# A change to a kernel

A Trainium2 kernel in raw Bass. Each change is traced through the code before it is run; then its result is given, and at the end why.

## The inputs

From the reference program:

~~~python
D_MODEL = 1024
BATCH = 1
SEQ = 256
DEPTH = 1
CHUNK = 64
PLE_DIM = 256
BRANCH_WIDTH = D_MODEL // 2
N_BRANCH = 4
SG_BLOCK = 128
SG_GROUPS = 4
SG_WIDTH = BRANCH_WIDTH
GLA_HEADS = 4
GLA_DK = 64
GLA_DV = BRANCH_WIDTH // GLA_HEADS
GLA_RANK = 16
GLA_TAU = 16.0
ATT_HEADS = 8
ATT_HD = BRANCH_WIDTH // ATT_HEADS
ATT_BAND = 9
MAX_REL = 256
REL_TABLE = CHUNK + MAX_REL
CONV_WIDTH = BRANCH_WIDTH
CONV_K = 31
D_FF = 4 * D_MODEL
EPS = 1e-6
NEG_INF = -1e30
IN_SPLITS = (SG_WIDTH, SG_WIDTH,
             GLA_HEADS * GLA_DK, GLA_HEADS * GLA_DK, GLA_HEADS * GLA_DV, GLA_HEADS * GLA_DV, GLA_RANK,
             ATT_HEADS * ATT_HD, ATT_HEADS * ATT_HD, ATT_HEADS * ATT_HD,
             CONV_WIDTH, CONV_WIDTH)
IN_COLS = 2 * SG_WIDTH + 2 * GLA_HEADS * GLA_DK + 2 * GLA_HEADS * GLA_DV + GLA_RANK + 3 * ATT_HEADS * ATT_HD + 2 * CONV_WIDTH
M_HEADS = 4
M_HEAD_DIM = 128
M_WIDTH = M_HEADS * M_HEAD_DIM
M_CONV = 4
M_CHUNK = 64
A_HEADS = 8
A_HEAD_DIM = 64
N_MOD = 6
def setup_inputs(seed=0):
    out = dict(first_inputs(seed))
    for name, value in second_inputs(seed + 1).items():
        if name != "x":
            out[name + "_2"] = value
    return out
def setup_inputs(seed=0):
    import zlib
    import numpy as np
    out = dict(_drawn_inputs(seed))
    spreads = {}
    factors = {'sg_ln_g': 4.262,
     'sg_ln_b': 8.0,
     'gla_b_a': 4.42,
     'gla_norm_g': 3.788,
     'conv_dw_b': 4.11,
     'conv_ln_g': 3.356,
     'conv_ln_b': 8.0,
     'b_gate': 8.0,
     'norm3_g': 8.0,
     'b_ple_gate': 8.0,
     'ada_b_2': 2.75,
     'norm1_g_2': 8.0,
     'norm2_g_2': 8.0,
     'normf_g_2': 26.611,
     'conv_b_2': 175.21,
     'm_norm_g_2': 31.552}
    for name, (base, spread) in spreads.items():
        noise = np.random.default_rng([zlib.crc32(name.encode()), seed]).standard_normal(out[name].shape)
        drawn = base * np.exp(spread * noise) if base else spread * noise
        out[name] = jnp.asarray(drawn.astype(out[name].dtype))
    for name, factor in factors.items():
        out[name] = (out[name] * factor).astype(out[name].dtype)
    return out
~~~

## The kernel

This version passes the check below. Parts that the changes do not touch are left out, as marked.

~~~python
from contextlib import ExitStack
import numpy as np
import concourse.bass as bass
from concourse import mybir
F32 = mybir.dt.float32
F32R = mybir.dt.float32r
I32 = mybir.dt.int32
ALU = mybir.AluOpType
ACT = mybir.ActivationFunctionType
AXX = mybir.AxisListType.X
D = 1024
T = 256
# ... lines 13 to 95 left out
    off, at = {}, 0
# ... lines 97 to 145 left out
BETWEEN = {40: 3, 68: 7, 183: 5}
STEPS = {
    "r1": ([3], [4], [3, 5]),
# ... lines 149 to 165 stand in the diff
    "A": ([185], [180, 181, 183, 187], [179, 180, 182, 186]),
    "final": ([], [199, 205, 211, 215], []),
    "ifg": ([186, 188], [182, 185, 187, 189], [182, 183, 188]),
# ... lines 169 to 190 left out
    def up(self, *name, by=1):
        self.n += by
        for each in (name if isinstance(name[0], tuple) else (name,)):
            self.value[each] = self.n
        return self.h, by
    def at(self, *name):
        return self.h, self.value[name] if self.fixed else 0
# ... lines 198 to 202 left out
    def wait_ge(self, h, value):
        if self.seen.get(h.name, 0) < value:
            self.seen[h.name] = value
            self.engine.wait_ge(h, value)
# ... lines 207 to 211 left out
def build(nc, A, out):
# ... lines 213 to 218 left out
    for name, after in STEPS.items():
        for of, each in zip(steps, after if isinstance(after, tuple) else (after,) * 3):
# ... lines 221 to 228 left out
    with ctx:
        def sb(name, shape, dt=F32, c=ctx):
            return c.enter_context(nc.sbuf_tensor(name, shape, dt))
        every = []
        def signals(names):
            of = [Signal(ctx.enter_context(nc.semaphore(name))) for name in names.split()]
            every.extend(of)
            return of
        raw = sb("raw", [128, NRAW, SLAB * 128])
        whi = sb("whi", [128, NHL, SLAB * 128], F32R)
        wlo = sb("wlo", [128, NHL, SLAB * 128], F32R)
# ... lines 240 to 245 stand in the diff
        mod = sb("mod", [128, 48])
        modg = sb("modg", [128, 24])
        shb = sb("shb", [128, 8])
        spare = sb("spare", [128, 1])[:, :]
        sb("gap0", [128, 16])
        Ahi = sb("Ahi", [128, KD, T], F32R)
        Alo = sb("Alo", [128, KD, T], F32R)
        t512 = [sb(f"t512_{i}", [128, 512]) for i in range(2)]
        nrm = sb("nrm", [128, 5 * T])
        acc, aw, std = nrm[:, 0:T], nrm[:, T:2 * T], nrm[:, 2 * T:3 * T]
        rbc, rbc2 = nrm[:, 3 * T:4 * T], nrm[:, 4 * T:5 * T]
        hv = [t512[i][:, j * T:(j + 1) * T] for i in range(2) for j in range(2)]
        banks = [ctx.enter_context(nc.psum_tensor(f"bank{i}", [128, 512], F32)) for i in range(8)]
        p1 = ExitStack()
        s1 = lambda name, shape, dt=F32: sb(name, shape, dt, p1)
        p1t = ExitStack()
        Ghi = sb("Ghi", [128, 8, 272], F32R, p1t)
        p1t.close()
# ... lines 264 to 274 left out
        Yhi = [s1(f"Yhi{i}", [128, 4, T], F32R) for i in range(3)]
        Ylo = [s1(f"Ylo{i}", [128, 4, T], F32R) for i in range(3)]
        St = s1("St", [128, 4, 2, 128])
        Zhi, Zlo = (Yhi[1], Yhi[2]), (Ylo[1], Ylo[2])
# ... lines 279 to 288 left out
        ypad = s1("ypad", [128, 4, 30 + T])
        cv = s1("cv", [128, 4, T])
        cg = s1("cg", [128, 4, T])
# ... lines 292 to 297 stand in the diff
        p1.close()
        p2 = ExitStack()
        s2 = lambda name, shape, dt=F32: sb(name, shape, dt, p2)
        Fhi = s2("Fhi", [128, 32, T], F32R)
        Flo = s2("Flo", [128, 32, T], F32R)
        Bhi = s2("Bhi", [128, 2, T], F32R)
        arows = s2("arows", [128, 4, 768])
        s2("gap8", [128, 16])
        aacc = s2("aacc", [128, 768])
        csil = s2("csil", [128, NADA])
        s2("gap2", [128, 2048 - 768 - NADA - 16])
# ... lines 309 to 314 stand in the diff
        g2 = modg[:, 16:24]
        araw = arows[:, :, :].rearrange("p a c -> p (a c)").rearrange("p (b e) -> p b e", b=3)
        aw2 = nrm[:, 0:2 * T]
        xb_ = Fhi[:, :, :].rearrange("p a t -> p (a t)")[:, 0:24 * T].rearrange("p (h k t) -> p h k t", h=2, k=8)
        hib, lob = xb_[:, 0, :, 0:T + 2], xb_[:, 1, :, 0:T + 2]
        p3 = ExitStack()
        s3 = lambda name, shape, dt=F32: sb(name, shape, dt, p3)
        Mhi, Mlo = s3("Mhi", [128, 8, T], F32R), s3("Mlo", [128, 8, T], F32R)
# ... lines 323 to 330 stand in the diff
        ifg = s3("ifg", [128, T])
        ift = s3("ift", [128, 2, 8])
        lf = s3("lf", [128, 2, 4])
        bcum = s3("bcum", [128, 2, 4])
        rcol = s3("rcol", [128, 2, 4])
        a8 = s3("a8", [128, 8, T])
        a8r0 = s3("a8r0", [128, 2, T])
        s3("gap5", [128, 64])
        av2 = s3("av2", [128, 2, 512])
        nhi = s3("nhi", [128, 2, T], F32R)
        nlo = s3("nlo", [128, 2, T], F32R)
        rc2 = s3("rc2", [128, 2, 128])
        rrow = s3("rrow", [128, T], F32R)
        pick = s3("pick", [128, 4], F32R)
        s3("gap4", [128, 120])
        Wt = s3("Wt", [128, 2, 384])
        Wp = s3("Wp", [128, 2, 384])
        mst = s3("mst", [128, 2, 16])
        s3("gap6", [128, 96])
        P3 = s3("P3", [128, 2, 2, 384])
# ... lines 351 to 369 left out
        Uhi = sb("Uhi", [128, NF2, T], F32R, p4)
        Ulo = sb("Ulo", [128, NF2, T], F32R, p4)
        sg_ = sb("sg_", [128, 2, 512], F32, p4)
        p4.close()
# ... lines 374 to 384 left out
        raw_in = signals(" ".join(f"raw{i}" for i in range(NRAW)))
        x_in = signals("x0 x1 x2")
        ar_in = signals("ar0 ar1 ar2 ar3")
        g1_in, cols_in, mats_in, bc1_in, sgw_in, wa2_in, tb_in, c_in, pos_in, pT_in, bc2_in, bg_in, stored = signals(
# ... lines 389 to 395 stand in the diff
        x4_m, x4_s, x4_v = signals("x4_m x4_s x4_v")
        ga_s, ga_v = signals("gain_s gain_v")
        ah_s, ah_v = signals("ahead_s ahead_v")
        xf_s, xf_v, xu_m, xu_s, xu_v = signals("xf_s xf_v xu_m xu_s xu_v")
        emb_s, emb_v, emb_m = signals("emb_s emb_v emb_m")
        conv_v, conv_s, conv_pe = signals("conv_v conv_s conv_pe")
        sg_v, sg_s, sg_pe = signals("sg_v sg_s sg_pe")
        gla_v, gla_s, gla_pe = signals("gla_v gla_s gla_pe")
        att_v, att_s, att_pe = signals("att_v att_s att_pe")
        att2_v, att2_s, att2_pe = signals("att2_v att2_s att2_pe")
        gate_s, merge_v, merge_s = signals("gate_s merge_v merge_s")
        res_v, trig_v, trig_s = signals("res_v trig_v trig_s")
        ada_v, ada_s, ada_pe, red_v, mod_v, mod_s = signals("ada_v ada_s ada_pe red_v mod_v mod_s")
        r2_v, aw_v, aw_pe, aw_s, rb_v = signals("r2_v aw_v aw_pe aw_s rb_v")
        shift_s, shift_v, mqk_v, mqk_s = signals("shift_s shift_v mqk_v mqk_s")
        fin_v, fin_s, ifg_v, ifg_s, ifg_pe = signals("fin_v fin_s ifg_v ifg_s ifg_pe")
        ml_v, ml_s, ml_pe, rope_v = signals("ml_v ml_s ml_pe rope_v")
        turn_in = signals("turn0 turn1")
        mo_s, gab_s, merge2_v, merge2_s = signals("mo_s gab_s merge2_v merge2_s")
# ... lines 415 to 428 left out
        def low(s):
# ... lines 430 to 433 left out
        def sync_program(sp):
            w = Waiting(sp)
            def load_slab(s):
                if s >= NRAW:
                    w.wait_ge(*hi.at(s - NRAW))
                    w.wait_ge(*low(s - NRAW))
                sp.dma_start(raw[:, s % NRAW, :], A["stream"][s]).then_inc(*raw_in[s % NRAW].up(s, by=16))
            def fetch(n):
                if n < NADA:
                    if n >= 4:
                        w.wait_ge(*ada_v.at(n - 4))
                    else:
                        w.wait_ge(*gla_s.at("hi", 3))
                        w.wait_ge(*gla_v.at("lo", 3))
                        w.wait_ge(*gla_pe.at("o", 1))
# ... lines 449 to 478 left out
            for name in NAMES:
                if name == "gt1":
                    w.wait_ge(*gla_pe.at("o", 1))
                    w.wait_ge(*gla_v.at("lo", 3))
# ... lines 483 to 520 left out
        def tensor_program(pe):
            w = Waiting(pe)
            def plain(b):
                pe.matmul(banks[b][:, 0:128], ones[:, :], mats[:, 0:128], start=True, stop=True)
            def between():
                for b in BETWEEN.values():
                    plain(b)
                    yield
            def total(tag, b):
# ... lines 530 to 535 stand in the diff
                for tt in range(2):
                    i = pe.matmul(banks[5][:, tt:tt + 1], t512[0][:, tt * 128:tt * 128 + 128], ones[:, 0:1],
                                  start=True, stop=True)
                i.then_inc(*summed.up("r1c"))
                pe.matmul(banks[3][:, 0:T], ones[:, :], t512[0][:, 0:T], start=True, stop=True
                          ).then_inc(*summed.up("r1"))
# ... lines 542 to 551 stand in the diff
                for tt in range(2):
                    w.wait_ge(*ga_s.at("rows", tt))
                    i = pe.transpose(banks[6][0:16, tt * 128:tt * 128 + 128], gat[:, tt, :], ident)
                i.then_inc(*gla_pe.up("ga"))
                yield
            def sg():
                for gp in range(2):
                    b = banks[(4, 7)[gp]]
                    w.wait_ge(*sgm_g.at("set"))
# ... lines 561 to 569 left out
            def gla():
# ... lines 571 to 575 left out
                i.then_inc(*gla_pe.up("z"))
                yield
                w.wait_ge(*mats_in.at("in"))
                w.wait_ge(*gla_v.at("la"))
                for tt in range(2):
                    i = pe.matmul(banks[5][:, tt * 256:(tt + 1) * 256], mat("U"), la[:, tt, :], start=True, stop=True)
                i.then_inc(*gla_pe.up("U"))
# ... lines 583 to 586 left out
                i.then_inc(*gla_pe.up("IND"))
                yield
                w.wait_ge(*drained("gv", 1))
                w.wait_ge(*gla_v.at("kd"))
                w.wait_ge(*gla_s.at("dec"))
                for c in range(4):
# ... lines 593 to 599 left out
                    i.then_inc(*gla_pe.up("c", c))
                yield
                w.wait_ge(*drained("gq", 0))
                w.wait_ge(*gla_v.at("state", 3))
                for pr in range(2):
                    for c in range(4):
                        at = slice(pr * 256 + c * 64, pr * 256 + c * 64 + 64)
                        for hf in range(2):
# ... lines 608 to 610 left out
                            if (pr, c) == (1, 3):
                                i.then_inc(*gla_pe.up("o", hf))
                yield
# ... lines 614 to 622 stand in the diff
                    for hf in range(2):
                        hs = slice(64 * hf, 64 * hf + 64)
                        b = banks[4 + hf]
# ... lines 626 to 629 left out
                        else:
                            w.wait_ge(*sg_v.at("add", 0, 1))
                            w.wait_ge(*gla_v.at("o", 1))
                        pe.matmul(b[:, 0:128], aq[hs, hp, 0:128], ak[hs, hp, 0:128], start=True, stop=True)
                        pe.matmul(b[:, 128:384], aq[hs, hp, 128:256], ak[hs, hp, 0:256], start=True, stop=True
                                  ).then_inc(*att_pe.up("s", hp, hf))
                    yield
                    for hf in range(2):
# ... lines 638 to 643 left out
                        i.then_inc(*att_pe.up("t", hp, hf))
# ... lines 645 to 648 left out
                    for hf in range(2):
# ... lines 650 to 654 left out
                        pe.matmul(o[:, 128:256], av[:, 1, h * 64:(h + 1) * 64], pt[:, 256:384], start=False,
                                  stop=True, skip_group_check=True).then_inc(*att_pe.up("o", hp, hf))
                    yield
            def sums():
# ... lines 659 to 661 left out
                for j in range(6):
                    i = pe.transpose(banks[6 + j // 4][:, j % 4 * 128:j % 4 * 128 + 128],
                                     aacc[:, j * 128:j * 128 + 128], ident)
# ... lines 665 to 671 stand in the diff
                pe.matmul(banks[6][:, 0:T], ones[:, :], aw2[:, 0:T], start=True, stop=True).then_inc(*aw_pe.up("aw"))
                yield
            def normed():
                w.wait_ge(*added.at("A", 4))
                w.wait_ge(*drained("mq1", 1))
                pe.matmul(banks[7][:, 0:T], ones[:, :], t512[0][:, 0:T], start=True, stop=True
                          ).then_inc(*summed.up("A"))
                yield
            def ifg_task():
# ... lines 681 to 685 left out
                pe.matmul(b[:, 4:8], ones[:, :], lf[:, 0, :], start=False, stop=True).then_inc(*ifg_pe.up("b"))
# ... lines 687 to 692 left out
            def mlstm():
                for hp in range(2):
                    for i in range(2):
# ... lines 696 to 700 left out
                        pe.matmul(b[:, 0:T], pick[:, h:h + 1].broadcast_to([128, 128]), rrow[:, :], start=True, stop=True
                                  ).then_inc(*ml_pe.up("b", hp, i))
# ... lines 703 to 705 left out
                    for i in range(2):
# ... lines 707 to 710 left out
                        pe.matmul(b[:, 128:384], qh[:, 128:256], kh[:, 0:256], start=True, stop=True
                                  ).then_inc(*ml_pe.up("qk", hp, i))
                    yield
                    for i in range(2):
# ... lines 715 to 718 left out
                        t.then_inc(*ml_pe.up("t", hp, i))
                    yield
                    for i in range(2):
# ... lines 722 to 726 left out
                        pe.matmul(b[:, 128:256], mv[:, 1, vs], Wt[:, i, 256:384], start=False, stop=True,
                                  skip_group_check=True).then_inc(*ml_pe.up("h", hp, i))
                    yield
# ... lines 730 to 738 stand in the diff
                    w.wait_ge(*rope_v.at("done", hp // 2))
                    w.wait_ge(*rope_v.at("done", 2 + hp // 2))
                    for hf in range(2):
# ... lines 742 to 779 left out
            def ready(name, k):
# ... lines 781 to 788 left out
                if name == "br1":
                    w.wait_ge(*gla_s.at("hi", k))
# ... lines 791 to 981 left out
        def vector_program(v):
# ... lines 983 to 1010 left out
            def split_x(gain, rb, m_, s_, v_, hi_, lo_):
                for k in range(10):
# ... lines 1013 to 1017 left out
                    if k >= 2:
                        j = k - 2
                        w.wait_ge(*s_.at(j))
                        v.tensor_tensor(lo_(j), hv[j % 4], hi_(j).bitcast(F32), ALU.subtract).then_inc(*v_.up(j))
                    if k % 2:
                        yield
            def split_shifted(gain, shift, rb, m_, s_, v_):
                def rest(k):
                    w.wait_ge(*s_.at(k))
                    v.scalar_tensor_tensor(out=Alo[:, k, :], in0=hv[k % 4], scalar=shift(k),
                                           in1=Ahi[:, k, :].bitcast(F32), op0=ALU.add, op1=ALU.subtract
                                           ).then_inc(*v_.up(k))
# ... lines 1030 to 1048 left out
                rest(4)
                yield
                scaled(7)
                rest(5)
                yield
                rest(6)
                rest(7)
# ... lines 1056 to 1063 left out
                yield from split_x(lambda k: col("n1g", k), rbc, xa_m, xa_s, xa_v,
                                   lambda k: Ahi[:, k, :], lambda k: Alo[:, k, :])
            def flat2(n):
                return scr[:, n * 512:n * 512 + 512].rearrange("p (j t) -> p j t", j=2)
# ... lines 1068 to 1073 stand in the diff
                w.wait_ge(*cols_in.at("in"))
                for n in TAPS:
                    for j, ct in taps[:n]:
                        y, c, o = ypad[:, ct, j:j + T], col("cw", ct * 31 + j), cv[:, ct, :]
                        if j == 0:
                            w.wait_ge(*drained_v.at("ca", ct // 2))
                            v.tensor_scalar(o, y, c, col("cb", ct), ALU.mult, ALU.add).then_inc(*conv_v.up("tap", j, ct))
                        else:
                            w.wait_ge(*conv_v.at("tap", j - 1, ct))
                            v.scalar_tensor_tensor(out=o, in0=y, scalar=c, in1=o, op0=ALU.mult, op1=ALU.add
                                                   ).then_inc(*conv_v.up("tap", j, ct))
                    taps = taps[n:]
                    yield
                mu, rs = cg[:, 0, :], cg[:, 1, :]
                for ct in range(4):
                    w.wait_ge(*conv_v.at("tap", 30, ct))
# ... lines 1090 to 1095 stand in the diff
                    v.tensor_tensor(cv[:, ct, :], cv[:, ct, :], mu, ALU.subtract).then_inc(*conv_v.up("cent", ct))
                yield
                w.wait_ge(*conv_s.at("sq"))
# ... lines 1099 to 1104 stand in the diff
                for ct in range(4):
                    w.wait_ge(*conv_v.at("rs"))
                    v.tensor_tensor(cv[:, ct, :], cv[:, ct, :], rs, ALU.mult).then_inc(*conv_v.up("norm", ct))
                yield
                for ct in range(4):
                    w.wait_ge(*conv_s.at("hi", ct))
                    v.tensor_tensor(Ylo[0][:, ct, :], ypad[:, ct, 0:T], Yhi[0][:, ct, :].bitcast(F32), ALU.subtract
                                    ).then_inc(*conv_v.up("lo", ct))
                    yield
            def sg():
                x, minus = [vt[:, tt, :] for tt in range(2)], stat[:, 12:14]
                w.wait_ge(*drained_s.at("v", 1))
                v.tensor_scalar(minus, stat[:, 0:2], -1.0 / 512, None, ALU.mult).then_inc(*sg_v.up("mean"))
# ... lines 1118 to 1121 left out
                for tt in range(2):
                    w.wait_ge(*sg_v.at("mean"))
# ... lines 1124 to 1149 left out
            def ga():
                w.wait_ge(*gla_pe.at("ga"))
                v.tensor_copy(aT[0:16, :], banks[6][0:16, 0:T]).then_inc(*drained_v.up(("ga", 0)))
                yield
            def gla():
                w.wait_ge(*bc1_in.at("in"))
                w.wait_ge(*gla_pe.at("z"))
                for tt in range(2):
                    i = v.tensor_tensor(la[:, tt, :], banks[5][:, tt * 256:(tt + 1) * 256], bc1[:, 0:256], ALU.add)
                    i.then_inc(*gla_v.up("z", tt))
                yield
                w.wait_ge(*gla_s.at("abs"))
                w.wait_ge(*gla_v.at("z", 1))
                v.tensor_scalar(la[:, :, :], la[:, :, :], 0.0, None, ALU.min).then_inc(*gla_v.up("min"))
                yield
                w.wait_ge(*gla_v.at("min"))
                w.wait_ge(*gla_s.at("ln"))
                v.tensor_tensor(la[:, :, :], la[:, :, :], lb[:, :, :], ALU.subtract).then_inc(*gla_v.up("la"))
                yield
                w.wait_ge(*gla_s.at("x"))
                w.wait_ge(*drained("gk", 1))
                v.tensor_tensor(lb[:, :, :], lb[:, :, :], gk[:, :, :], ALU.mult).then_inc(*gla_v.up("kd"))
                yield
                for c in range(4):
                    b = banks[(5, 6, 7, 4)[c]]
                    w.wait_ge(*gla_pe.at("c", c))
                    if c:
                        w.wait_ge(*gla_s.at("dec"))
                        w.wait_ge(*gla_v.at("state", c - 1))
# ... lines 1179 to 1186 left out
                                                           in1=src, op0=ALU.mult, op1=ALU.add)
                    i.then_inc(*gla_v.up("state", c))
                    if c % 2:
# ... lines 1190 to 1195 stand in the diff
                    v.tensor_tensor(o, b[:, :], s, ALU.mult).then_inc(*gla_v.up("o", hf))
                    w.wait_ge(*gla_v.at("o", hf))
                    w.wait_ge(*drained("gr", 1))
                    for pr in range(2):
                        h = 2 * pr + hf
                        v.scalar_tensor_tensor(out=gr[:, h, :], in0=o[:, pr * 256:(pr + 1) * 256],
                                               scalar=col("glag", h), in1=gr[:, h, :], op0=ALU.mult, op1=ALU.mult
                                               ).then_inc(*gla_v.up("w", h))
                    yield
                    for pr in range(2):
                        h = 2 * pr + hf
                        w.wait_ge(*gla_s.at("hi", h))
                        v.tensor_tensor(Ylo[2][:, h, :], gr[:, h, :], Yhi[2][:, h, :].bitcast(F32), ALU.subtract
                                        ).then_inc(*gla_v.up("lo", h))
# ... lines 1210 to 1241 left out
            def att():
                w.wait_ge(*tbm_g.at("set"))
# ... lines 1244 to 1304 left out
            def sums():
# ... lines 1306 to 1316 left out
                for i, (sc, gn) in enumerate(((8, "m1g"), (32, "m2g"))):
# ... lines 1318 to 1324 left out
                yield
            def r2():
                fg = cols[:, COFF["fg"]:COFF["fg"] + 8]
# ... lines 1328 to 1333 stand in the diff
                w.wait_ge(*rstd.at("r2"))
                v.tensor_tensor(rbc2, rbc, rbc, ALU.mult).then_inc(*r2_v.up("sq"))
                yield
# ... lines 1337 to 1343 left out
            def normed():
                w.wait_ge(*sq.at("A", 1))
                v.tensor_tensor(t512[0][:, :], t512[0][:, :], t512[1][:, :], ALU.add).then_inc(*added.up("A", 1))
                yield
                for p in (2, 3):
                    w.wait_ge(*added.at("A", p - 1))
                    w.wait_ge(*sq.at("A", p))
                    v.tensor_tensor(t512[0][:, :], t512[0][:, :], t512[1][:, :], ALU.add).then_inc(*added.up("A", p))
                    if p == 3:
                        w.wait_ge(*added.at("A", p))
                        v.tensor_tensor(t512[0][:, 0:T], t512[0][:, 0:T], t512[0][:, T:2 * T], ALU.add
                                        ).then_inc(*added.up("A", 4))
# ... lines 1356 to 1377 left out
            def mconv():
                w.wait_ge(*mpad_g.at("set"))
# ... lines 1380 to 1414 left out
            def mlstm():
                sc = float(np.float32(128 ** -0.5))
                HF = range(2)
                def low(hp):
# ... lines 1419 to 1560 left out
                        v.tensor_tensor(aw2[:, 0:T], aw2[:, 0:T], aw2[:, T:2 * T], ALU.add).then_inc(*aw_v.up("sum"))
# ... lines 1562 to 1822 left out
        def scalar_program(a):
            w = Waiting(a)
            highs = set()
            def high_part(s):
# ... lines 1827 to 1832 left out
                if name := beside(s):
                    x, y = narrow(name, s, raw[:, s % NRAW, :], joined[name][0])
                    a.activation(y, x, ACT.Copy).then_inc(*hi.up(s))
                    return
                a.activation(whi[:, s % NHL, :], raw[:, s % NRAW, :], ACT.Copy).then_inc(*hi.up(s))
            def square(tag, p, t):
                a.activation(t, H[:, 2 * p:2 * p + 2, :], ACT.Square).then_inc(*sq.up((tag, p)))
            def square_root(tag, b):
                w.wait_ge(*cols_in.at("in"))
                w.wait_ge(*summed.at(tag))
                a.activation(std, banks[b][:, 0:T], ACT.Sqrt, scale=1.0 / D, bias=col("eps")).then_inc(*root.up(tag))
            def split_x(m_, s_, hi_):
                for k in range(8):
                    w.wait_ge(*m_.at(k))
                    a.activation(hi_(k), hv[k % 4], ACT.Copy).then_inc(*s_.up(k))
# ... lines 1848 to 1855 left out
            def r1():
                w.wait_ge(*cols_in.at("in"))
                w.wait_ge(*summed.at("r1c"))
# ... lines 1859 to 1864 left out
                    w.wait_ge(*mm.at("v", p))
                    a.activation(vt[:, p, :], main["v", p][:, :], ACT.Gelu_apprx_tanh, scale=stat[:, 10 + p:11 + p],
                                 accum_out=stat[:, p:p + 1]).then_inc(*drained_s.up(("v", p)))
# ... lines 1868 to 1879 stand in the diff
                             ).then_inc(*conv_s.up("sd"))
                yield
                for ct in range(4):
                    w.wait_ge(*conv_v.at("norm", ct))
                    a.activation(ypad[:, ct, 0:T], cv[:, ct, :], ACT.Silu, bias=col("clb", ct), scale=col("clg", ct)
                                 ).then_inc(*conv_s.up("z", ct))
                    w.wait_ge(*conv_s.at("z", ct))
                    a.activation(Yhi[0][:, ct, :], ypad[:, ct, 0:T], ACT.Copy).then_inc(*conv_s.up("hi", ct))
                    yield
            def sg():
                for tt in range(2):
                    w.wait_ge(*sg_v.at("mean"))
                    a.activation(scr[:, 512 * tt:512 * tt + 512], vt[:, tt, :], ACT.Square, bias=stat[:, 12 + tt:13 + tt],
                                 accum_out=stat[:, 2 + tt:3 + tt]).then_inc(*sg_s.up("sq", tt))
                w.wait_ge(*sg_s.at("sq", 1))
# ... lines 1895 to 1897 left out
                for gp in range(2):
                    w.wait_ge(*sg_v.at("mul", gp))
                    a.activation(flat(Yhi[0], gp), scr[:, gp * 512:(gp + 1) * 512], ACT.Copy
                                 ).then_inc(*sg_s.up("hi", gp))
                    yield
            def gla():
                w.wait_ge(*gla_v.at("z", 1))
                a.activation(lb[:, :, :], la[:, :, :], ACT.Abs).then_inc(*gla_s.up("abs"))
                yield
                w.wait_ge(*gla_s.at("abs"))
                a.activation(lb[:, :, :], lb[:, :, :], ACT.Exp, scale=-1.0).then_inc(*gla_s.up("exp"))
                yield
                w.wait_ge(*gla_s.at("exp"))
                a.activation(lb[:, :, :], lb[:, :, :], ACT.Ln, bias=1.0).then_inc(*gla_s.up("ln"))
                yield
                w.wait_ge(*gla_pe.at("U"))
                a.activation(lb[:, :, :], banks[5][:, :], ACT.Exp, scale=1.0 / 16).then_inc(*gla_s.up("x"))
                w.wait_ge(*gla_pe.at("IND"))
                a.activation(dec[:, :, :], banks[6][:, 0:8], ACT.Exp, scale=1.0 / 16).then_inc(*gla_s.up("dec"))
                yield
                for hf in range(2):
# ... lines 1919 to 1924 stand in the diff
                                 ).then_inc(*gla_s.up("root", hf))
                    yield
                    for pr in range(2):
                        h = 2 * pr + hf
                        w.wait_ge(*gla_v.at("w", h))
                        a.activation(Yhi[2][:, h, :], gr[:, h, :], ACT.Copy).then_inc(*gla_s.up("hi", h))
# ... lines 1931 to 1940 left out
            def turned(hp, bank0, buf, s_, pe_):
                for hf in range(2):
# ... lines 1943 to 1945 left out
                    a.activation(buf[hf][1], banks[bank0 + hf][:, 0:384], ACT.Copy).then_inc(*s_.up("p", hp, hf))
            def att():
                for hp in range(4):
# ... lines 1949 to 1952 left out
                    w.wait_ge(*att_pe.at("o", hp, 1))
                    a.activation(Yhi[1][:, hp, :], banks[3][:, 0:T], ACT.Copy).then_inc(*att_s.up("hi", hp))
                    yield
            def att2():
                for hp in range(4):
# ... lines 1958 to 1967 left out
                    a.activation(Yahi[:, hp, :], t, ACT.Copy).then_inc(*att2_s.up("hi", hp))
# ... lines 1969 to 1976 left out
                    yield
            def ada():
                w.wait_ge(*c_in.at("in"))
# ... lines 1980 to 1985 stand in the diff
                yield
            def xb():
                yield from split_shifted(lambda k: mod[:, k:k + 1], xb_m, xb_s)
            def x4():
                yield from split_shifted(lambda k: mod[:, 24 + k:25 + k], x4_m, x4_s)
            def emb():
                for p in range(4):
# ... lines 1993 to 1999 left out
                    i.then_inc(*sq.up("aw", p))
                    yield
            def normed():
# ... lines 2003 to 2006 left out
                for p in (2, 3):
                    w.wait_ge(*added.at("A", p - 1))
# ... lines 2009 to 2019 left out
            def ifg_task():
                w.wait_ge(*ifg_v.at("ift", 1))
                a.activation(lf[:, :, :], ift[:, :, 4:8], ACT.Abs).then_inc(*ifg_s.up("abs"))
                w.wait_ge(*ifg_s.at("abs"))
                a.activation(lf[:, :, :], lf[:, :, :], ACT.Exp, scale=-1.0).then_inc(*ifg_s.up("exp"))
# ... lines 2025 to 2031 stand in the diff
                yield
            def mlstm():
                for hp in range(2):
# ... lines 2035 to 2043 left out
                    for i in range(2):
                        w.wait_ge(*ml_pe.at("t", hp, i))
                        a.activation(Wt[:, i, :], banks[3 + i][:, 0:384], ACT.Copy).then_inc(*ml_s.up("p", hp, i))
                    yield
                    for i in range(2):
                        w.wait_ge(*ml_pe.at("h", hp, i))
                        a.activation(hsc[:, i, 0, :], banks[3 + i][:, 0:T], ACT.Square).then_inc(*ml_s.up("q", hp, i))
                    for i in range(2):
                        w.wait_ge(*ml_s.at("q", hp, i))
                        if hp:
                            w.wait_ge(*ml_pe.at("n", hp - 1, i))
                        a.activation(nhi[:, i, :], hsc[:, i, 0, :], ACT.Copy).then_inc(*ml_s.up("nhi", hp, i))
                    yield
                    for i in range(2):
                        w.wait_ge(*ml_pe.at("n", hp, i))
# ... lines 2059 to 2061 left out
                    for i in range(2):
                        h = 2 * hp + i
                        w.wait_ge(*ml_v.at("y", h))
                        a.activation(Ymhi[:, h, :], hsc[:, i, 1, :], ACT.Copy).then_inc(*ml_s.up("hi", h))
# ... lines 2066 to 2073 left out
            def mfin():
                for p in range(4):
# ... lines 2076 to 2080 left out
                    w.wait_ge(*mpad_g.at("set"))
# ... lines 2082 to 2258 left out
            def after(name):
# ... lines 2260 to 2264 left out
                if name == "ff1":
                    w.wait_ge(*pT_in.at("in"))
                    a.activation(Bhi[:, :, :], pT, ACT.Copy).then_inc(*emb_s.up("hi"))
                if name == "ple":
                    w.wait_ge(*rstd.at("r2"))
# ... lines 2270 to 2278 left out
                if name == "dz":
                    for h in range(2):
                        w.wait_ge(*summed.at("r5", h))
                        a.activation(std[:, h:h + 1], banks[3 + h][:, 0:1], ACT.Sqrt, scale=1.0 / D, bias=col("eps")
                                     ).then_inc(*root.up("r5", h))
                    w.wait_ge(*sq.at("r5", 7, 1))
                    a.activation(H[:, 7, :], H[:, 7, :], ACT.Copy, scale=col("mfg", 7)).then_inc(*fg_s.up("dz"))
# ... lines 2286 to 2290 left out
            w.wait_ge(*ones_v.at("set"))
            a.activation(spare, ones[:, 0:1], ACT.Copy)
            w.wait_ge(*g1_in.at("in"))
            for q in range(2):
# ... lines 2295 to 2297 left out
                a.activation(whi[:, 0, c], raw[:, 0, c], ACT.Copy).then_inc(*hi.up(("half", q), (q - 1,)))
# ... lines 2299 to 2302 left out
            for p, t in enumerate((t512[0][:, :], t512[1][:, :], scr[:, 0:512], scr[:, 512:1024])):
                square("r1", p, t)
            for name in NAMES:
# ... lines 2306 to 2313 left out
                    for task in s_steps.get(n, ()):
                        if task in tasks:
                            next(tasks[task], None)
# ... lines 2317 to 2322 stand in the diff
            g.memset(sgw[64:128, :, 0:64], 0.0).then_inc(*sgm_g.up("set"))
            w.wait_ge(*sgm_g.at("set"))
            w.wait_ge(*tb_in.at("in"))
            g.memset(TB[0:64, :, 64:128], NEG).then_inc(*tbm_g.up("first"))
            w.wait_ge(*tbm_g.at("first"))
            g.memset(TB[0:64, :, 320:384], NEG).then_inc(*tbm_g.up("set"))
            w.wait_ge(*tbm_g.at("set"))
            w.wait_ge(*mm.at("pg", 3))
            w.wait_ge(*aw_v.at(3))
            g.memset(mpad[:, :, 0:3], 0.0).then_inc(*mpad_g.up("set"))
            w.wait_ge(*mpad_g.at("set"))
            g.memset(rc2[:, :, :], 0.0).then_inc(*mpad_g.up("rc"))
# ... lines 2335 to 2352 left out
        end = LIMIT.get((w, c0), c0 + n)
# ... lines 2354 to 2452 left out
~~~

## The check

Each version is built for the chip and then run in the instruction-level simulator with its race detector on. The run must end, and the outputs must be finite and agree with the reference within bounds. A version can fail by a data race, a semaphore race, a deadlock, NaN or inf, wrong values, a read of memory that it has not written, or a refusal by the build. The simulator fills memory that was never written with NaN and refuses most reads of bytes that still belong to an earlier tile. The race detector takes semaphore waits and drains, with what follows from them, as order. Queue order serves between TensorE's matmuls and transposes, except in the row-tile case below; on another engine it does not order a compute instruction's write after an earlier compute instruction's read, whatever the distance. It also counts as data races, when nothing orders them, two engines on one PSUM bank and 32-partition quadrant, reads included; two matmuls from different row tiles of one tiling mode into one bank and quadrant; and two Pool instructions in which different Q7 cores both read or both write the same 16 partitions, the cores being counted from each operand's start partition. A wait on an engine's compute instruction covers its earlier compute instructions. Most reads of SBUF or PSUM bytes last written under another tensor's name are refused, padding included.

## Change 1, to the kernel above

~~~diff
--- before.py
+++ after.py
@@ -149,17 +149,17 @@
     "xa": ([], [5, 6, 7, 9, 10], [5, 6, 7, 9]),
     "ga": ([12], [13], []),
     "sg": ([15, 15], [9, 12, 13, 16, 17, 22, 24, 25, 26], [10, 23, 24]),
-    "gla": ([19, 26, 28, 32, 34, 39], [20, 22, 24, 27, 29, 30, 36, 38, 41, 43],
-            [20, 21, 22, 26, 33, 34, 37, 39, 42]),
+    "gla": ([19, 26, 28, 32, 35, 40], [20, 22, 24, 27, 29, 30, 35, 37, 39, 40, 42, 44],
+            [20, 21, 22, 26, 33, 35, 38, 40, 43]),
     "att": ([44, 49, 50.5, 50.5, 55, 56, 56, 61, 62.5, 62.5, 67, 68],
             [n for h in range(4) for n in (45 + 6 * h, 47 + 6 * h, 51 + 6 * h)],
             [n for h in range(4) for n in (45 + 6 * h, 49 + 6 * h, 50 + 6 * h)]),
-    "conv": ([73, 78.5], [*(n for n in range(18, 70) if n not in (36, 41, 63, 64)), 72, 75, 76, 79, 80, 81, 82, 83],
-             [73, 75, 78, 79, 80, 81, 82]),
+    "conv": ([73, 78.5], [*(n for n in range(18, 70) if n not in (36, 41, 63, 64)), 72, 73, 75, 76, 78, 79, 80, 81, 82, 83],
+             [72, 73, 75, 77, 78, 79, 80, 81, 82]),
     "trig": ([], [98, 100, 102, 104, 106, 108], [104, 110]),
     "ada": ([], ADA, [58]),
     "sums": ([SUMS], [SUMS + 1, SUMS + 2], []),
-    "r2": ([98], [96, 100, 101], [98]),
+    "r2": ([99], [96, 98, 101, 102], [97, 99]),
     "xb": ([], [173, 174, 175, 176, 177, 177], [174, 175, 176, 177]),
     "emb": ([], [165, 167, 169], [165, 167, 169]),
     "aw": ([173], [], []),
@@ -240,6 +240,7 @@
         cols = sb("cols", [128, NCOL])
         mats = sb("mats", [128, NMAT])
         ones = sb("ones", [128, 128])
+        onesr = sb("onesr", [128, 128], F32R)
         cosT = sb("cosT", [128, T])
         sinT = sb("sinT", [128, T])
         H = sb("H", [128, KD, T])
@@ -292,6 +293,9 @@
         dec = s1("dec", [128, 2, 4])
         stat = s1("stat", [128, 16])
         scr = s1("scr", [128, 1024])
+        p1s = ExitStack()
+        sumc = sb("sumc", [128, 2, T], F32R, p1s)
+        p1s.close()
         P1 = s1("P1", [128, 2, 384])
         stat2 = s1("stat2", [128, 16])
         gat = s1("gat", [128, 2, 16])
@@ -309,6 +313,7 @@
         Blo = s2("Blo", [128, 2, T], F32R)
         ple = s2("ple", [128, 8, T])
         ftmp = s2("ftmp", [128, 512])
+        sum2 = s2("sum2", [128, 2, T], F32R)
         p2.close()
         posi, ki = ple[:, 0, :].bitcast(I32), ple[:, 1, :].bitcast(I32)
         ang, kf, pT = ple[:, 2, :], ple[:, 3, :], ple[:, 4:6, :]
@@ -323,8 +328,7 @@
         mv = s3("mv", [128, 2, 512])
         mo = s3("mo", [128, 4, T])
         bgates = s3("bgates", [128, 8])
-        onesr = s3("onesr", [128, 128], F32R)
-        s3("gap3", [128, 8])
+        s3("gap3", [128, 136])
         bc2 = s3("bc2", [128, 512])
         mpad = s3("mpad", [128, 8, 3 + T])
         mqk = s3("mqk", [128, 8, T])
@@ -389,7 +393,7 @@
             "g1 cols_l mats_l bc1_l sgw_l wa2_l tb_l c_l pos_l pT_l bc2_l bg_l stored")
         hi, lo_v, mm, drained_s, drained_v = signals("hi lo_v mm drained_s drained_v")
         sq, added, summed, root, rstd = signals("sq added summed root rstd")
-        ones_v, pad_g, sgm_g, tbm_g, mpad_g = signals("ones_v pad_g sgm_g tbm_g mpad_g")
+        ones_v, ones_g, pad_g, sgm_g, tbm_g, mpad_g = signals("ones_v ones_g pad_g sgm_g tbm_g mpad_g")
         xh_s, xh_v = signals("xh_s xh_v")
         xa_m, xa_s, xa_v = signals("xa_m xa_s xa_v")
         xb_m, xb_s, xb_v = signals("xb_m xb_s xb_v")
@@ -530,6 +534,10 @@
                 w.wait_ge(*ones_v.at("set"))
                 w.wait_ge(*added.at(tag, 3))
                 pe.matmul(banks[b][:, 0:T], ones[:, :], acc, start=True, stop=True).then_inc(*summed.up(tag))
+            def streamed(b, high, low):
+                w.wait_ge(*ones_g.at("set"))
+                pe.matmul(b, onesr[:, :], high, start=True, stop=False)
+                return pe.matmul(b, onesr[:, :], low, start=False, stop=True)
             def r1():
                 w.wait_ge(*ones_v.at("set"))
                 w.wait_ge(*added.at("r1", 4))
@@ -542,10 +550,9 @@
                 yield
             def conv():
                 w.wait_ge(*att_v.at("lo", 3))
-                for n, tag in enumerate(("mean", "var")):
-                    w.wait_ge(*conv_v.at("sum", tag))
-                    pe.matmul(banks[3][:, 0:T], ones[:, :], scr[:, n * 512:n * 512 + T], start=True, stop=True
-                              ).then_inc(*conv_pe.up(tag))
+                for tag in ("mean", "var"):
+                    w.wait_ge(*conv_v.at("rest", tag))
+                    streamed(banks[3][:, 0:T], sumc[:, 0, :], sumc[:, 1, :]).then_inc(*conv_pe.up(tag))
                     yield
             def ga():
                 w.wait_ge(*mats_in.at("in"))
@@ -614,9 +621,8 @@
                 for hf in range(2):
                     if hf:
                         w.wait_ge(*gla_s.at("root", 0))
-                    w.wait_ge(*gla_s.at("sq", hf))
-                    pe.matmul(banks[7][:, :], ones[:, :], scr[:, 0:512], start=True, stop=True
-                              ).then_inc(*gla_pe.up("n", hf))
+                    w.wait_ge(*gla_v.at("rest", hf))
+                    streamed(banks[7][:, :], Yhi[2][:, 1::2, :], Ylo[2][:, 1::2, :]).then_inc(*gla_pe.up("n", hf))
                     yield
             def att():
                 for hp in range(4):
@@ -665,7 +671,8 @@
                 i.then_inc(*ada_pe.up("turned"))
                 yield
             def r2():
-                total("r2", 3)
+                w.wait_ge(*added.at("r2", 4))
+                streamed(banks[3][:, 0:T], sum2[:, 0, :], sum2[:, 1, :]).then_inc(*summed.up("r2"))
                 yield
             def weighted():
                 w.wait_ge(*aw_v.at("sum"))
@@ -730,9 +737,7 @@
                     for i in range(2):
                         w.wait_ge(*ml_v.at("hb", hp, i))
                         w.wait_ge(*ml_v.at("nlo", hp, i))
-                        pe.matmul(banks[3 + i][:, 0:T], onesr[:, :], nhi[:, i, :], start=True, stop=False)
-                        pe.matmul(banks[3 + i][:, 0:T], onesr[:, :], nlo[:, i, :], start=False, stop=True
-                                  ).then_inc(*ml_pe.up("n", hp, i))
+                        streamed(banks[3 + i][:, 0:T], nhi[:, i, :], nlo[:, i, :]).then_inc(*ml_pe.up("n", hp, i))
                     yield
             def att2():
                 for hp in range(4):
@@ -1068,6 +1073,10 @@
             def added_up(tag, x, y):
                 w.wait_ge(*conv_v.at("pairs", tag))
                 v.tensor_tensor(x, x, y, ALU.add).then_inc(*conv_v.up("sum", tag))
+            def rest(tag, n):
+                w.wait_ge(*conv_s.at("high", tag))
+                v.tensor_tensor(sumc[:, 1, :], scr[:, n * 512:n * 512 + T], sumc[:, 0, :].bitcast(F32), ALU.subtract
+                                ).then_inc(*conv_v.up("rest", tag))
             def conv():
                 taps = [(j, ct) for j in range(31) for ct in range(4)]
                 w.wait_ge(*pad_g.at("set"))
@@ -1090,6 +1099,8 @@
                 v.tensor_tensor(flat2(0), cv[:, 0:2, :], cv[:, 2:4, :], ALU.add).then_inc(*conv_v.up("pairs", "mean"))
                 added_up("mean", scr[:, 0:T], scr[:, T:2 * T])
                 yield
+                rest("mean", 0)
+                yield
                 w.wait_ge(*conv_s.at("mu"))
                 for ct in range(4):
                     w.wait_ge(*conv_v.at("tap", 30, ct))
@@ -1099,6 +1110,8 @@
                 v.tensor_tensor(flat2(1), ypad[:, 0:2, 0:T], ypad[:, 2:4, 0:T], ALU.add
                                 ).then_inc(*conv_v.up("pairs", "var"))
                 added_up("var", scr[:, 512:512 + T], scr[:, 512 + T:1024])
+                yield
+                rest("var", 1)
                 yield
                 w.wait_ge(*conv_s.at("sd"))
                 v.reciprocal(rs, cg[:, 2, :]).then_inc(*conv_v.up("rs"))
@@ -1190,6 +1203,12 @@
                         yield
                 for hf in range(2):
                     b, s, o = banks[(6, 5)[hf]], scr[:, 0:512], scr[:, 512:1024]
+                    w.wait_ge(*gla_s.at("high", hf))
+                    if hf:
+                        w.wait_ge(*gla_pe.at("n", 0))
+                    v.tensor_tensor(Ylo[2][:, 1::2, :], s.rearrange("p (a t) -> p a t", a=2),
+                                    Yhi[2][:, 1::2, :].bitcast(F32), ALU.subtract).then_inc(*gla_v.up("rest", hf))
+                    yield
                     w.wait_ge(*gla_s.at("root", hf))
                     v.reciprocal(s, s).then_inc(*gla_v.up("r", hf))
                     w.wait_ge(*gla_v.at("r", hf))
@@ -1328,6 +1347,9 @@
                 v.tensor_tensor(g2, fg, fg, ALU.mult).then_inc(*mod_v.up("fg2"))
                 w.wait_ge(*mod_v.at("fg2"))
                 v.tensor_scalar(g2, g2, EPS, None, ALU.add).then_inc(*mod_v.up("g2"))
+                yield
+                w.wait_ge(*sq.at("r2", 4))
+                v.tensor_tensor(sum2[:, 1, :], acc, sum2[:, 0, :].bitcast(F32), ALU.subtract).then_inc(*added.up("r2", 4))
                 yield
                 reciprocal("r2", rbc)
                 yield
@@ -1868,12 +1890,22 @@
                 yield
             def xa():
                 yield from split_x(xa_m, xa_s, lambda k: Ahi[:, k, :])
+            def high(tag, n):
+                w.wait_ge(*conv_v.at("sum", tag))
+                if n:
+                    w.wait_ge(*conv_pe.at("mean"))
+                a.activation(sumc[:, 0, :], scr[:, n * 512:n * 512 + T], ACT.Copy).then_inc(*conv_s.up("high", tag))
             def conv():
+                w.wait_ge(*att_pe.at("o", 3, 1))
+                high("mean", 0)
+                yield
                 w.wait_ge(*conv_pe.at("mean"))
                 a.activation(cg[:, 0, :], banks[3][:, 0:T], ACT.Copy, scale=1.0 / 512).then_inc(*conv_s.up("mu"))
                 yield
                 w.wait_ge(*conv_v.at("cent", 3))
                 a.activation(ypad[:, :, 0:T], cv[:, :, :], ACT.Square).then_inc(*conv_s.up("sq"))
+                yield
+                high("var", 1)
                 yield
                 w.wait_ge(*conv_pe.at("var"))
                 a.activation(cg[:, 2, :], banks[3][:, 0:T], ACT.Sqrt, scale=1.0 / 512, bias=col("eps")
@@ -1919,6 +1951,9 @@
                     w.wait_ge(*gla_pe.at("o", hf))
                     w.wait_ge(*(gla_v.at("o", 0) if hf else sg_v.at("lo", 1)))
                     a.activation(scr[:, 0:512], banks[(6, 5)[hf]][:, :], ACT.Square).then_inc(*gla_s.up("sq", hf))
+                    w.wait_ge(*gla_s.at("sq", hf))
+                    a.activation(Yhi[2][:, 1::2, :], scr[:, 0:512].rearrange("p (a t) -> p a t", a=2), ACT.Copy
+                                 ).then_inc(*gla_s.up("high", hf))
                     yield
                     w.wait_ge(*gla_pe.at("n", hf))
                     a.activation(scr[:, 0:512], banks[7][:, :], ACT.Sqrt, scale=1.0 / 128, bias=col("eps")
@@ -1980,6 +2015,9 @@
                 a.activation(csil[:, :], csil[:, :], ACT.Silu).then_inc(*ada_s.up("c"))
                 yield
             def r2():
+                w.wait_ge(*added.at("r2", 3))
+                a.activation(sum2[:, 0, :], acc, ACT.Copy).then_inc(*sq.up("r2", 4))
+                yield
                 square_root("r2", 3)
                 w.wait_ge(*mod_v.at("g2"))
                 a.activation(g2, g2, ACT.Sqrt).then_inc(*mod_s.up("g2"))
@@ -2025,7 +2063,6 @@
                 yield
                 w.wait_ge(*ifg_s.at("exp"))
                 a.activation(lf[:, :, :], lf[:, :, :], ACT.Ln, bias=1.0).then_inc(*ifg_s.up("ln"))
-                a.activation(onesr[:, :], ones[:, :], ACT.Copy).then_inc(*ifg_s.up("ones"))
                 yield
                 w.wait_ge(*ifg_pe.at("rows"))
                 a.activation(rrow[:, :], banks[3][:, 128:384], ACT.Copy).then_inc(*ifg_s.up("rhi"))
@@ -2317,6 +2354,7 @@
                 after(name)
         def gpsimd_program(g):
             w = Waiting(g)
+            g.memset(onesr[:, :], 1.0).then_inc(*ones_g.up("set"))
             g.memset(ypad[:, :, 0:30], 0.0).then_inc(*pad_g.up("set"))
             w.wait_ge(*pad_g.at("set"))
             w.wait_ge(*sgw_in.at("in"))
~~~

### Trace

1. The hunks, in order.
- STEPS: new step lists for gla, conv and r2.
- `onesr` moves from p3 to the permanent area, 128 x F32R = 512 B. Its old place becomes padding: `gap3` of 136 floats.
- `sumc` [128,2,256] F32R (2048 B) is opened over the start of `P1`.
- `sum2`, 2048 B, is added at the tail of p2.
- New semaphore `ones_g`.
- PE: helper `streamed`, two accumulating matmuls with `onesr`. It is used by conv (bank 3), gla (bank 7), r2 (bank 3) and mlstm (banks 3 and 4).
- VectorE: `rest` for conv, gla and r2.
- ScalarE: `high` for conv, gla and r2. The copy of `ones` into `onesr` goes.
- Pool: memset of `onesr`.

2. Layout of p3. Old `onesr` plus `gap3` was 512 + 32 = 544 B, and the new gap is 136 x 4 = 544 B. Every later p3 tensor keeps its relative place. The move shifts everything after `ones` by 512 B alike. The SBUF total cannot be formed, because NRAW, NHL and several tensors are left out. The growth is at most 2560 B.

3. Layout of p2. `sum2` follows Fhi, Flo (65536), Bhi 2048, arows 12288, the aacc block 64 + 3072 + 5056 = 8192, Blo 2048, ple 8192 and ftmp 2048. It therefore sits at 100352 to 102400 of the phase. Its first writer is ScalarE, after `added.at("r2", 3)`. That sum follows the residual, which takes in the p1 branch outputs, so the p1 users there should lie behind it. The printed p3 tensors end at 78912; the rest are left out. The r2 reads finish around step 99, while the mLSTM phase begins around step 173.

4. `onesr`. Does a user read it before it is written? `streamed` opens with `w.wait_ge(*ones_g.at("set"))`, and the memset is the first Pool instruction, with nothing before it to block. The bytes are no longer an overlay. The removed `ifg_s.up("ones")` has no printed waiter, and the mlstm users now carry the `ones_g` wait. The value 1.0 is exact after rounding. Whether the builder accepts a float32r memset as a rounded source, the Trainium skill does not say. The output dtype is F32R, as the matmul operand's is. A small risk remains.

5. Generator counts for gla.
- PE has six: z 19, U/IND 26, c 28, o 32, n0 35, n1 40.
- VectorE had 4 + 2 + 2x2 = 10 and now has 4 + 2 + 2x3 = 12: rest0 35, o0 37, lo0 39, rest1 40, o1 42, lo1 44. The list has 12 entries.
- ScalarE adds no yield. Its nine are abs, exp, ln, x/dec, sq0+high0 at 33, root0 at 35, hi0/hi2 with sq1+high1 at 38, root1 at 40, last hi at 43.

6. Can these wait in a ring? o0 (32) precedes sq0/high0 (33), then rest0 (35), n0 (35), root0 (35), o0/w0/w2 on VectorE (37), hi0, hi2, sq1, high1 (38), lo0 (39), rest1, n1, root1 (40). Every link points forward or within a step. Within steps 35 and 40, PE waits for VectorE of the same step. That would close a ring only if VectorE drained that step's main matmul before its task and PE ran its task before that matmul. The printed part of ScalarE's loop puts tasks before `after(name)`. The VectorE and PE loops are left out, so no ring is shown.

7. GLA buffers, hf = 0. `high` writes Yhi[2] heads 1 and 3 from scr after `gla_s.at("sq", 0)`. `rest` waits `gla_s.at("high", 0)`, reads scr and Yhi, and writes Ylo heads 1 and 3. PE waits `gla_v.at("rest", 0)`, which carries `high` with it. root0 then overwrites scr. The ScalarE read in `high` and the VectorE read in `rest` are both behind n0, on which root0 waits.

8. GLA buffers, hf = 1. ScalarE waits `gla_v.at("o", 0)` before sq1, and that covers rest0 and every earlier read of `scr[:, 0:512]`, the part that sq1 writes. high1 rewrites Yhi heads 1 and 3. n0's read is over, since root0 waited `gla_pe.at("n", 0)`. rest1 rewrites Ylo after its own wait on n 0. The final hi for heads 1 and 3 waits on w, which is later than rest1 and root1, so n1 has read them. The final lo for heads 1 and 3 follows root1, so n1 is again finished. The even heads, final after hf = 0, are never touched by `1::2`.

9. Bank 7. Its last earlier reader is state 2, and PE has waited `gla_v.at("state", 3)`. n1 follows `gla_s.at("root", 0)`, which read bank 7. The output is 512 fp32, one bank. The moving operand is [128,2,256], 512 columns against a flat 512 output. The kernel's ACTIVATEs mix such shapes (`dec` from a flat bank slice); for a matmul the free size agrees. Both matmuls use the full array, the first with start=True and the second adding, which fits the accumulation rule in the Trainium skill's PSUM page.

10. conv counts. VectorE has 48 tap entries, then sum 72, rest 73, cent 75, var sum 76, rest 78, rs/norm 79, lo 80 to 83, which is ten. ScalarE has high 72, mu 73, sq 75, high 77, sd 78, four z/hi at 79 to 82, which is nine. Both match their lists. PE runs at 73 and 78.5.

11. `sumc` over `P1`. Could attention still read P1? `high("mean", 0)` comes after `w.wait_ge(*att_pe.at("o", 3, 1))`, the last attention matmul, which depends on every transpose of P1. Both halves are written before PE reads them, under the name `sumc`. For var, high waits `conv_pe.at("mean")` and rest waits that high, so both overwrites follow the mean matmul; rest's own earlier read is behind it too. Bank 3 for var: PE waits rest var, behind high var on ScalarE, which is behind the mu read. Bank 3 for mean keeps `att_v.at("lo", 3)`.

12. Could a later-phase load reach `sumc` before step 78? P1 was already live through attention while the `arows` fetches could run after gla, so those bytes should be clear of arows. The guards of the loads into ple are left out. `scr`, allocated just before P1, has to survive until the same conv sums. No race is shown.

13. r2. ScalarE at 97 copies acc into sum2 half 0 and signals sq ("r2", 4). VectorE at 98 subtracts into half 1 and signals added 4. PE at 99 and ScalarE at 99 follow. The list lengths are 1, 4 and 2, which agree with the yields. The keys ("r2", 4) are new and match between `up` and `at`. The `added` wait by ScalarE now stands one step before its old wait on the total; the producing lines are left out.

14. Numerics. Each sum is split into a rounded part and its remainder, both multiplied by ones and added in fp32. The remainder's own rounding is far below the bounds, and no square or epsilon term is lost.

15. Weighing. No fault is certain. The open points are the float32r memset, the same-step waits at 35, 40 and 73, and unseen overlays or space. The riskiest new access is the reuse of the odd heads of Yhi[2] and Ylo[2] as scratch twice; `w.wait_ge(*gla_pe.at("n", 0))` in the vector task and the scalar wait on n before root close it. The forecast is a pass.

Verdict before the run: it passes the check (chance of passing: 75 in 100).

### Result

The version was refused by the build.

~~~text
AssertionError: memset: ap has dtype dt.float32r, which MEMSET cannot write (the compiler back end fails NEFF generation with NCC_IXCG864, an ISA check); memset a float32 bitcast of the access pattern instead, ap.bitcast(dt.float32), which fills it with the constant's float32 bits (a float32r matmul truncates the low 12 mantissa bits of whatever the tile holds)
  line 2487, in kernel: build(nc, A, o)
  line 2380, in build: program(engine)
  line 2357, in gpsimd_program: g.memset(onesr[:, :], 1.0).then_inc(*ones_g.up("set"))
~~~

## Trying a fix

Step 4 left this open: the build refuses MEMSET on dt.float32r, raised at line 2357 by `g.memset(onesr[:, :], 1.0)`, which replaced the ScalarE copy. The write must go through a float32 bitcast; 1.0 has zero low 12 mantissa bits, so no value is lost. The other printed memsets passed unchanged.

~~~diff
--- before.py
+++ after.py
@@ -2355,5 +2355,5 @@
         def gpsimd_program(g):
             w = Waiting(g)
-            g.memset(onesr[:, :], 1.0).then_inc(*ones_g.up("set"))
+            g.memset(onesr[:, :].bitcast(F32), 1.0).then_inc(*ones_g.up("set"))
             g.memset(ypad[:, :, 0:30], 0.0).then_inc(*pad_g.up("set"))
             w.wait_ge(*pad_g.at("set"))
~~~

The bitcast gives the memset a float32 output and keeps the tensor's name, its 512 bytes and the `ones_g` signal, so this refusal should go. No wait, count or space total changes. The remaining risk is what the refusal hid: the same-step waits at 35, 40 and 73 and the overlays of `sumc` and `sum2`, none of which has run yet, and how they fit with the left-out lines. A pass is the likelier result. Chance of passing: 77 in 100.

The patched version passed the check.

The run confirms the repair: the float32 view ends the refusal, and no second fault was hidden behind it. It cures the fault with no added order, gives up no part of the change, and no other printed memset needs mending. The try said that the write must go through a float32 bitcast; that holds for a memset only, since the ACTIVATE copy of the version before wrote the float32r tile directly. The overlays of `sumc` and `sum2` and the same-step waits passed together, not one by one, and the patched version was not run on a chip.

## Why change 1 failed

The rule comes from the message: MEMSET cannot write float32r, and the dtype that counts is the one on the access pattern it is given. `onesr` is declared `F32R`, so an unqualified slice carries that dtype into the instruction.

Before the change an ACTIVATE, `a.activation(onesr[:, :], ones[:, :], ACT.Copy)`, filled the tile, so no memset had a float32r output there. The view with `.bitcast(F32)` names the same bytes and leaves the matmul operands float32r.

On a chip. The build refuses this version, so no program exists and nothing reaches a chip.

The trace in hindsight. Step 4 reached the exact line and asked "Whether the builder accepts a float32r memset", then added "The output dtype is F32R, as the matmul operand's is" and left it as "A small risk remains". Matching the consumer's dtype says nothing about what the writing instruction can produce.

The printed code gave warning. The printed memsets whose declarations are visible go to F32 tiles: `ypad`, `mpad` and `rc2`. Where VectorE reads an F32R tile as an ordinary input, the printed code takes `.bitcast(F32)`. The new line was a pairing of instruction and dtype with no printed precedent, and it deserved more weight than step 15 gave it when it listed the memset among the open points but called the reuse of the odd heads the riskiest access. The patched version passed with that reuse unchanged.

To carry over. When a change moves the filling of a float32r tile from an ACTIVATE copy to a memset, check that the memset's output is given as a float32 bitcast, because MEMSET cannot write float32r.
